# A change to a kernel

A Trainium2 kernel in Tile. Each change is traced through the code before it is run; then its result is given, and at the end why.

## The inputs

From the reference program:

~~~python
D_MODEL = 1024
BATCH = 1
SEQ = 1024
DEPTH = 1
N_META = 16
GRID_W = 64
HEAD_DIM = 128
N_Q_HEADS = 8
N_KV_HEADS = 2
Q_GROUP = N_Q_HEADS // N_KV_HEADS
Q_WIDTH = N_Q_HEADS * HEAD_DIM
KV_WIDTH = N_KV_HEADS * HEAD_DIM
RNN_WIDTH = D_MODEL
RNN_BLOCKS = 8
RNN_BLOCK = RNN_WIDTH // RNN_BLOCKS
CONV_W = 4
CONV_PAD_L = CONV_W // 2
CONV_PAD_R = CONV_W - 1 - CONV_PAD_L
RG_C = 8.0
ROPE_THETA = 10000.0
ROPE_AXIS_DIM = HEAD_DIM // 2
ROPE_PAIRS = ROPE_AXIS_DIM // 2
Q_BLOCK = 128
D_FF = ((8 * D_MODEL + 3 * 256 - 1) // (3 * 256)) * 256
IN_WIDTH = Q_WIDTH + 2 * KV_WIDTH + 2 * RNN_WIDTH + 2 * D_MODEL
EPS = 1e-6
kernel_name = 'hybrid_rglru_axial_gqa_encoder_block'
_drawn_inputs = setup_inputs
def setup_inputs(seed: int = 0) -> dict:
    key = jax.random.key(seed)
    ks = jax.random.split(key, 20)
    f32 = jnp.float32
    def nrm(k, shape, fan_in):
        return jax.random.normal(k, shape, f32) * (fan_in ** -0.5)
    x = jax.random.normal(ks[0], (BATCH, SEQ, D_MODEL), f32)
    meta_tokens = jax.random.normal(ks[1], (N_META, D_MODEL), f32)
    norm1_g = 1.0 + 0.05 * jax.random.normal(ks[2], (DEPTH, D_MODEL), f32)
    w_in = nrm(ks[3], (DEPTH, D_MODEL, IN_WIDTH), D_MODEL)
    conv_w = nrm(ks[4], (DEPTH, CONV_W, RNN_WIDTH), CONV_W)
    conv_b = 0.02 * jax.random.normal(ks[5], (DEPTH, RNN_WIDTH), f32)
    rg_wa = nrm(ks[6], (DEPTH, 2, RNN_BLOCKS, RNN_BLOCK, RNN_BLOCK), RNN_BLOCK)
    rg_ba = 0.02 * jax.random.normal(ks[7], (DEPTH, 2, RNN_WIDTH), f32)
    rg_wx = nrm(ks[8], (DEPTH, 2, RNN_BLOCKS, RNN_BLOCK, RNN_BLOCK), RNN_BLOCK)
    rg_bx = 0.02 * jax.random.normal(ks[9], (DEPTH, 2, RNN_WIDTH), f32)
    a_c = jax.random.uniform(ks[10], (DEPTH, 2, RNN_WIDTH), f32, 0.9, 0.999)
    s = a_c ** (1.0 / RG_C)
    rg_lambda = jnp.log(s) - jnp.log1p(-s)
    q_norm_g = 1.0 + 0.05 * jax.random.normal(ks[11], (DEPTH, HEAD_DIM), f32)
    k_norm_g = 1.0 + 0.05 * jax.random.normal(ks[12], (DEPTH, HEAD_DIM), f32)
    w_out = nrm(ks[13], (DEPTH, D_MODEL, D_MODEL), D_MODEL)
    norm2_g = 1.0 + 0.05 * jax.random.normal(ks[14], (DEPTH, D_MODEL), f32)
    w_ffn_in = nrm(ks[15], (DEPTH, D_MODEL, 2 * D_FF), D_MODEL)
    w_ffn_out = nrm(ks[16], (DEPTH, D_FF, D_MODEL), D_FF)
    return {'x': x, 'meta_tokens': meta_tokens, 'norm1_g': norm1_g, 'w_in': w_in,
            'conv_w': conv_w, 'conv_b': conv_b, 'rg_wa': rg_wa, 'rg_ba': rg_ba,
            'rg_wx': rg_wx, 'rg_bx': rg_bx, 'rg_lambda': rg_lambda,
            'q_norm_g': q_norm_g, 'k_norm_g': k_norm_g, 'w_out': w_out,
            'norm2_g': norm2_g, 'w_ffn_in': w_ffn_in, 'w_ffn_out': w_ffn_out}
def setup_inputs(seed=0):
    import zlib
    import numpy as np
    out = dict(_drawn_inputs(seed))
    spreads = {}
    factors = {'meta_tokens': 2.69, 'rg_ba': 41.979, 'rg_bx': 27.751, 'q_norm_g': 8.0, 'k_norm_g': 8.0}
    for name, (base, spread) in spreads.items():
        noise = np.random.default_rng([zlib.crc32(name.encode()), seed]).standard_normal(out[name].shape)
        drawn = base * np.exp(spread * noise) if base else spread * noise
        out[name] = __import__('jax').numpy.asarray(drawn.astype(out[name].dtype))
    for name, factor in factors.items():
        out[name] = (out[name] * factor).astype(out[name].dtype)
    return out
~~~

## The kernel

This version passes the check below. Parts that the changes do not touch are left out, as marked.

~~~python
import math
from contextlib import ExitStack
import concourse.bass as bass
import concourse.tile as tile
from concourse import mybir
from concourse._compat import with_exitstack
F32 = mybir.dt.float32
F32R = mybir.dt.float32r
F16 = mybir.dt.float16
BF16 = mybir.dt.bfloat16
AF = mybir.ActivationFunctionType
ALU = mybir.AluOpType
AX = mybir.AxisListType
ENG = mybir.EngineType
PSUM = bass.MemoryType.PSUM
D = 1024
T = 1024
NM = 16
NK = T + NM
HD = 128
NH = 8
NKV = 2
NB = 8
DFF = 2816
NF = DFF // 128
EPS = 1e-6
C0 = NM + 512
PG = 4 * C0
KC = 348
KLO = T + 128
KPAIR = KLO + T
COL_Q, COL_K, COL_XR, COL_GR, COL_GA, COL_GM = 0, 1024, 1536, 2560, 3584, 4608
N_PAGES = 15
N_T4 = 12
N_T2 = 10
N_EARLY = 3
@with_exitstack
def tile_hybrid_encoder_block(
    ctx: ExitStack,
    tc: tile.TileContext,
    x: bass.AP,
    meta_tokens: bass.AP,
    norm1_g: bass.AP,
    w_in: bass.AP,
    conv_w: bass.AP,
    conv_b: bass.AP,
    rg_wa: bass.AP,
    rg_ba: bass.AP,
    rg_wx: bass.AP,
    rg_bx: bass.AP,
    rg_lambda: bass.AP,
    q_norm_g: bass.AP,
    k_norm_g: bass.AP,
    w_out: bass.AP,
    norm2_g: bass.AP,
    w_ffn_in: bass.AP,
    w_ffn_out: bass.AP,
    ident_in: bass.AP,
    cos_in: bass.AP,
    sin_in: bass.AP,
    out: bass.AP,
):
    nc = tc.nc
    V, S, G, PE, SP = nc.vector, nc.scalar, nc.gpsimd, nc.tensor, nc.sync
    x = x[0]
    out = out[0]
    w_in = w_in[0]
    w_out = w_out[0]
    w_ffn_in = w_ffn_in[0]
    w_ffn_out = w_ffn_out[0]
    dram = ctx.enter_context(tc.tile_pool(name="dram", bufs=1, space=bass.MemoryType.DRAM))
    const = ctx.enter_context(tc.tile_pool(name="const", bufs=1))
    pages = ctx.enter_context(tc.tile_pool(name="pages", bufs=N_PAGES))
    small = ctx.enter_context(tc.tile_pool(name="small", bufs=4))
    rawp = ctx.enter_context(tc.tile_pool(name="rawp", bufs=3))
    small.tile([128, 24], F32, bufs=1, name="shift")
    def page(shape, dtype, name):
        return pages.tile(shape, dtype, tag="pg", name=name)
    def raw_tile(shape):
        return rawp.tile(shape, F32, tag="raw", name="raw")
    def f32(ap):
        return ap.bitcast(F32)
    def split(src, hi, lo, eng=None):
        S.activation(out=hi, in_=src, func=AF.Copy)
        (eng or V).tensor_tensor(out=lo, in0=src, in1=f32(hi), op=ALU.subtract)
    def mm3(ps, terms):
        n = len(terms)
        for k, (lh, ll, rh, rl) in enumerate(terms):
            PE.matmul(out=ps, lhsT=lh, rhs=rh, start=(k == 0), stop=False)
            PE.matmul(out=ps, lhsT=lh, rhs=rl, start=False, stop=False)
            PE.matmul(out=ps, lhsT=ll, rhs=rh, start=False, stop=(k == n - 1))
    ident = const.tile([128, 128], F32, name="ident")
    SP.dma_start(out=ident, in_=ident_in)
    ones = const.tile([1, 128], F32, name="ones")
    V.memset(ones, 1.0)
    mask = const.tile([1, 3 * KC - NK], F32, name="mask")
    V.memset(mask, -1e30)
    q_d = [dram.tile([HD, T], F32, name=f"q_d{h}") for h in range(NH)]
    rm_d = [dram.tile([128, T], F32, name=f"rm_d{b}") for b in range(NB)]
    mix_d = [dram.tile([4, 128, T], F32, name=f"mix_d{kh}") for kh in range(2)]
    def rstd(sq_sum, n, count, tag, scale=1.0):
        k = sq_sum.shape[1]
        v, sd, r, e = (small.tile([128, 4], F32, tag=tag + nm, name=tag + nm)[:n, :k] for nm in ("v", "s", "r", "e"))
        V.tensor_scalar(out=v, in0=sq_sum, scalar1=1.0 / count, scalar2=EPS, op0=ALU.mult, op1=ALU.add)
        S.activation(out=sd, in_=v, func=AF.Sqrt)
        V.reciprocal(out=r, in_=sd)
        V.tensor_tensor(out=e, in0=r, in1=r, op=ALU.mult)
        V.tensor_tensor(out=e, in0=e, in1=v, op=ALU.mult)
        V.tensor_scalar(out=e, in0=e, scalar1=-0.5 * scale, scalar2=1.5 * scale, op0=ALU.mult, op1=ALU.add)
        V.tensor_tensor(out=r, in0=r, in1=e, op=ALU.mult)
        return r
    def norm_rows(rows, n, gain, y):
        ss = small.tile([128, 1], F32, name="ss")
        S.activation(out=y, in_=rows, func=AF.Square, accum_out=ss[:n])
        r = rstd(ss[:n], n, D, "n")
        V.scalar_tensor_tensor(out=y, in0=rows, scalar=r, in1=gain[:n], op0=ALU.mult, op1=ALU.mult)
    def real(c):
        return NM if c == 0 else 0
    kv_pool = tc.tile_pool(name="kv", bufs=1)
    kvp = kv_pool.__enter__()
    kT = kvp.tile([128, 2, NKV, NK], F32R, name="kT")
    vt = kvp.tile([128, 9, 2, NKV * HD], F16, name="vt")
    undo = kvp.tile([128, 1], F32, name="undo")
    X = [[[None, None], [None, None]], [[None, None], [None, None]]]
# ... lines 125 to 128 left out
    def xs(hl, kk, c, a, b):
        return X[hl][kk // 4][c][:, kk % 4, a:b]
    psp = tc.tile_pool(name="ps0", bufs=1, space=PSUM)
    ps0 = psp.__enter__()
    def bank0(name):
        tag, bufs = ("bs", 4) if name in ("xT", "gate", "qTps") else ("bk", 4)
        return ps0.tile([128, 512], F32, tag=tag, bufs=bufs, name=name)
    def load_block(col, eng=None):
        raw = raw_tile([128, 8, 128])
        SP.dma_start(out=raw, in_=w_in[:, col:col + 128].rearrange("(k p) c -> p k c", p=128))
        w = page([128, 2, 8, 128], F32R, "wblk")
        split(raw, w[:, 0], w[:, 1], eng)
        return w
    def feat_project(ps, w, c, a, b):
        mm3(ps, [(w[:, 0, kk], w[:, 1, kk], xs(0, kk, c, a, b), xs(1, kk, c, a, b)) for kk in range(8)])
    REAL = [(0, NM, C0, 0), (1, 0, 512, 512)]
    ALL = [(0, 0, C0 // 2, 0), (0, C0 // 2, C0, C0 // 2), (1, 0, 512, C0)]
    def project(name, w, chunks):
        for c, a, e, o in chunks:
            ps = bank0(name)
            feat_project(ps[:, 0:e - a], w, c, a, e)
            yield ps[:, 0:e - a], o, e - a
    p1a_pool = tc.tile_pool(name="p1a", bufs=2)
    pa = p1a_pool.__enter__()
    g1b = pa.tile([128, D], F32, bufs=1, name="g1b")
    qgb = pa.tile([128, HD], F32, bufs=1, name="qgb")
    kgb = pa.tile([128, HD], F32, bufs=1, name="kgb")
    rope = page([128, 2, 8, HD], F32, "rope")
    cosT, sinT = rope[:, 0], rope[:, 1]
    vm = pa.tile([128, NKV * HD], F32, bufs=1, name="vm")
    xt = {}
    slots = []
    def load_x(t):
        if not slots:
            p = page([128, 2, D], F32, "xp")
            slots.extend([p[:, 0], p[:, 1]])
        d = slots.pop(0)
        if t == "m":
            xt[t] = d[:NM]
            SP.dma_start(out=xt[t], in_=meta_tokens)
        else:
            xt[t] = d
            SP.dma_start(out=d, in_=x[128 * t:128 * t + 128])
    def load_group(col, js=range(4), eng=None):
        gp = []
        for j in js:
            raw = raw_tile([128, 2, 512])
            SP.dma_start(out=raw, in_=w_in[256 * j:256 * j + 256, col:col + 512].rearrange("(k p) c -> p k c", p=128))
            w = page([128, 2, 2, 512], F32R, "wgrp")
            split(raw, w[:, :, 0], w[:, :, 1], eng)
            gp.append(w)
        return gp
    def norm1_rows(t):
        y = pa.tile([128, D], F32, name="y")
        n = NM if t == "m" else 128
        norm_rows(xt.pop(t), n, g1b, y[:n])
        return t, y
    def norm1_T(t, y):
        n, c, o = (NM, 0, 0) if t == "m" else (128, t // 4, real(t // 4) + 128 * (t % 4))
        for kh in range(2):
            ps = bank0("xT")
            for k in range(4):
                PE.transpose(out=ps[:, n * k:n * k + n], in_=y[:n, 512 * kh + 128 * k:512 * kh + 128 * k + 128], identity=ident[:n, :n])
            src = ps[:, 0:4 * n].rearrange("p (k t) -> p k t", k=4)
            split(src, X[0][kh][c][:, :, o:o + n], X[1][kh][c][:, :, o:o + n])
    def nat_project(ps, w, c, o):
        mm3(ps, [(xs(0, kk, c, o, o + 128), xs(1, kk, c, o, o + 128), w[kk // 2][:, kk % 2, 0], w[kk // 2][:, kk % 2, 1]) for kk in range(8)])
    def swap_terms(dst, src, sn, nh):
        s4 = src.rearrange("p h (a f i) -> p h a f i", a=2, f=2)
        d4 = dst.rearrange("p h (a f i) -> p h a f i", a=2, f=2)
        n4 = sn.rearrange("p (a f i) -> p a f i", a=2, f=2)
        for f in range(2):
            V.tensor_tensor(
                out=d4[:, :, :, f], in0=s4[:, :, :, 1 - f],
                in1=n4[:, :, f].unsqueeze(1).to_broadcast([128, nh, 2, 32]), op=ALU.mult,
            )
    def head_norm_rope(ps, n, nh, gain, t, scale):
        src = ps.rearrange("p (h d) -> p h d", h=nh)
        sq = pa.tile([128, HD], F32, name="sq")
        ss = small.tile([128, 4], F32, name="hs")
        for h in range(nh):
            S.activation(out=sq[:n], in_=src[:, h], func=AF.Square, accum_out=ss[:n, h:h + 1])
        r = rstd(ss[:n, :nh], n, HD, "h", scale)
        qn = pa.tile([128, 4, HD], F32, bufs=3, name="qn")
        for h in range(nh):
# ... lines 214 to 216 left out
        qs = pa.tile([128, 4, HD], F32, name="qs")
        swap_terms(qs[:, :nh], qn[:, :nh], sinT[:, t], nh)
        V.tensor_tensor(out=qn[:, :nh], in0=qn[:, :nh], in1=cosT[:, t].unsqueeze(1).to_broadcast([128, nh, HD]), op=ALU.mult)
        V.tensor_tensor(out=qn[:, :nh], in0=qn[:, :nh], in1=qs[:, :nh], op=ALU.add)
        return qn
    def emit_kv(t, w):
        c, o, n = (0, 0, NM) if t == "m" else (t // 4, real(t // 4) + 128 * (t % 4), 128)
        ps = bank0("kvps")
        nat_project(ps, w, c, o)
        if t == "m":
            S.activation(out=vm[:NM], in_=ps[:NM, 256:512], func=AF.Copy)
        else:
            S.activation(out=vf[:, t], in_=ps[:, 256:512], func=AF.Copy)
        return head_norm_rope(ps[:n, 0:256], n, NKV, kgb, t, 1.0)
    def emit_kT(t, kn):
        n, o = (NM, T) if t == "m" else (128, 128 * t)
        ps = bank0("kTps")
        for h in range(NKV):
            PE.transpose(out=ps[:, n * h:n * h + n], in_=kn[:n, h], identity=ident[:n, :n])
        split(ps[:, 0:NKV * n].rearrange("p (h t) -> p h t", h=NKV), kT[:, 0, :, o:o + n], kT[:, 1, :, o:o + n])
    def emit_q(t, w):
        ps = bank0("qps")
        nat_project(ps, w, t // 4, real(t // 4) + 128 * (t % 4))
        return head_norm_rope(ps, 128, 4, qgb, t, HD ** -0.5)
    def emit_qT(t, g, qn):
        ps = bank0("qTps")
        for h in range(4):
            PE.transpose(out=ps[:, 128 * h:128 * h + 128], in_=qn[:, h], identity=ident)
        st = pa.tile([128, 4, 128], F32, name="qst")
        S.activation(out=st, in_=ps.rearrange("p (h t) -> p h t", h=4), func=AF.Copy)
        for h in range(4):
            SP.dma_start(out=q_d[4 * g + h][:, 128 * t:128 * t + 128], in_=st[:, h])
    warm = small.tile([128, 1], F32, bufs=1, name="warm")
    V.memset(warm, 1.0)
    S.activation(out=warm, in_=warm, func=AF.Sqrt)
    load_x(0)
    SP.dma_start(out=g1b, in_=norm1_g.to_broadcast([128, D]))
    ys = [norm1_rows(0)]
    wkv = load_group(COL_K, [0])
    load_x(1)
    wkv += load_group(COL_K, [1], G)
    norm1_T(*ys.pop(0))
    ys.append(norm1_rows(1))
    wkv += load_group(COL_K, [2])
    wkv += load_group(COL_K, [3])
    norm1_T(*ys.pop(0))
    SP.dma_start(out=kgb, in_=k_norm_g.to_broadcast([128, HD]))
    SP.dma_start(out=cosT, in_=cos_in)
    SP.dma_start(out=sinT, in_=sin_in)
    SP.dma_start(out=qgb, in_=q_norm_g.to_broadcast([128, HD]))
    vf = pa.tile([128, 8, NKV * HD], F32, bufs=1, name="vf")
    ready = []
    def flush(lag):
        while len(ready) > lag:
            fn, *a = ready.pop(0)
            fn(*a)
    for t in list(range(8)) + ["m"]:
# ... lines 274 to 276 left out
        if t == 2:
            load_x("m")
            norm1_T(*norm1_rows("m"))
        ready.append((emit_kT, t, emit_kv(t, wkv)))
        flush(2)
    rows = pa.tile([88, 128], F32, bufs=1, name="rows")
    SP.dma_start(out=rows[0:16], in_=rg_ba[0].rearrange("r (b c) -> (r b) c", c=128))
    SP.dma_start(out=rows[16:32], in_=rg_bx[0].rearrange("r (b c) -> (r b) c", c=128))
    SP.dma_start(out=rows[32:48], in_=rg_lambda[0].rearrange("r (b c) -> (r b) c", c=128))
    SP.dma_start(out=rows[48:80], in_=conv_w[0].rearrange("j (b c) -> (j b) c", c=128))
    SP.dma_start(out=rows[80:88], in_=conv_b.rearrange("o (b c) -> (o b) c", c=128))
    cst = const.tile([128, 88], F32, name="cst")
    cL = const.tile([128, 16], F32, name="cL")
    ncL = const.tile([128, 16], F32, name="ncL")
    def emit_consts():
        ps = bank0("cps")
        PE.transpose(out=ps[:, 0:88], in_=rows, identity=ident[:88, :88])
        V.tensor_copy(out=cst, in_=ps[:, 0:88])
        lam = cst[:, 32:48]
        ng = const.tile([128, 16], F32, name="ng")
        z = const.tile([128, 16], F32, name="z")
        w = const.tile([128, 16], F32, name="lw")
        w2 = const.tile([128, 16], F32, name="lw2")
        acc = const.tile([128, 16], F32, name="lacc")
        V.tensor_scalar(out=ng, in0=lam, scalar1=-1.0, scalar2=None, op0=ALU.mult)
        V.tensor_tensor(out=z, in0=lam, in1=ng, op=ALU.min)
        S.activation(out=z, in_=z, func=AF.Exp)
        V.tensor_scalar(out=w, in0=z, scalar1=2.0, scalar2=None, op0=ALU.add)
        V.reciprocal(out=w, in_=w)
        V.tensor_tensor(out=w, in0=w, in1=z, op=ALU.mult)
        V.tensor_tensor(out=w2, in0=w, in1=w, op=ALU.mult)
        V.tensor_scalar(out=acc, in0=w2, scalar1=1.0 / 17, scalar2=1.0 / 15, op0=ALU.mult, op1=ALU.add)
# ... lines 309 to 311 left out
        V.tensor_tensor(out=acc, in0=acc, in1=w, op=ALU.mult)
        V.tensor_scalar(out=ng, in0=ng, scalar1=0.0, scalar2=None, op0=ALU.max)
        V.scalar_tensor_tensor(out=acc, in0=acc, scalar=2.0, in1=ng, op0=ALU.mult, op1=ALU.add)
        V.tensor_scalar(out=cL, in0=acc, scalar1=8.0, scalar2=None, op0=ALU.mult)
        V.tensor_scalar(out=ncL, in0=acc, scalar1=-8.0, scalar2=None, op0=ALU.mult)
    def emit_v():
        mx = small.tile([128, 2], F32, bufs=1, name="mx")
        V.memset(mx, 0.0)
        V.tensor_reduce(out=mx[:, 0:1], in_=vf, axis=AX.XY, op=ALU.max, apply_absolute_value=True)
        V.tensor_reduce(out=mx[:NM, 1:2], in_=vm[:NM], axis=AX.X, op=ALU.max, apply_absolute_value=True)
        m1 = small.tile([128, 1], F32, bufs=1, name="m1")
        V.tensor_tensor(out=m1, in0=mx[:, 0:1], in1=mx[:, 1:2], op=ALU.max)
        ma = small.tile([128, 1], F32, bufs=1, name="ma")
        G.partition_all_reduce(ma, m1, 128, bass.bass_isa.ReduceOp.absmax)
        V.tensor_scalar(out=ma, in0=ma, scalar1=1e-30, scalar2=None, op0=ALU.max)
        V.tensor_scalar(out=undo, in0=ma, scalar1=2.0 ** -29, scalar2=None, op0=ALU.mult)
        V.tensor_scalar(out=m1, in0=ma, scalar1=2.0 ** -14, scalar2=None, op0=ALU.mult)
        vsc = small.tile([128, 1], F32, bufs=1, name="vsc")
        V.reciprocal(out=vsc, in_=m1)
        V.memset(vt[:, 8], 0.0)
        S.activation(out=vt[:, 0:8, 0], in_=vf, func=AF.Copy, scale=vsc)
        V.scalar_tensor_tensor(out=vt[:, 0:8, 1], in0=vf, scalar=vsc, in1=vt[:, 0:8, 0], op0=ALU.mult, op1=ALU.subtract)
        for p in (0, 32):
            S.activation(out=vt[p:p + NM, 8, 0], in_=vm[:NM], func=AF.Copy, scale=vsc[:NM])
        V.scalar_tensor_tensor(out=vt[64:64 + NM, 8, 0], in0=vm[:NM], scalar=vsc[:NM], in1=vt[:NM, 8, 0], op0=ALU.mult, op1=ALU.subtract)
# ... lines 337 to 346 left out
    def next_block():
        while cols and len(loaded) < 3:
            loaded.append(load_block(cols.pop(0)))
        return loaded.pop(0)
# ... lines 351 to 353 left out
    p1b_pool = tc.tile_pool(name="p1b", bufs=1, reuse_waits="tile")
    pb = p1b_pool.__enter__()
    def load_gates(b):
        raw = pb.tile([128, 2, 2, 128], F32, name="graw")
        SP.dma_start(out=raw[:, :, 0], in_=rg_wa[0][:, b].rearrange("r c d -> c r d"))
        SP.dma_start(out=raw[:, :, 1], in_=rg_wx[0][:, b].rearrange("r c d -> c r d"))
        w = pb.tile([128, 2, 2, 2, 128], F32R, name="gw")
        split(raw, w[:, 0], w[:, 1])
        return w
    def xr_project(b, parts):
        xp = pb.tile([128, NK + 3], F32, name="xrp")
        G.memset(xp[:, 0:2], 0.0)
        G.memset(xp[:, NK + 2:NK + 3], 0.0)
        for ps, o, n in parts:
            S.activation(out=xp[:, 2 + o:2 + o + n], in_=ps, func=AF.Copy)
        xc = pb.tile([128, NK], F32, bufs=2, name="xc")
        S.activation(out=xc, in_=xp[:, 0:NK], func=AF.Identity, scale=cst[:, 48 + b:49 + b], bias=cst[:, 80 + b:81 + b])
# ... lines 371 to 374 left out
        xh = pb.tile([128, 2, NK], F32R, name="xch")
        split(xc, xh[:, 0], xh[:, 1])
        return xc, xh
    def gm_project(b, w):
        sg = pb.tile([128, T], F32, name="sg")
        for ps, o, n in project("gm", w, REAL):
            S.activation(out=sg[:, o:o + n], in_=ps, func=AF.Sigmoid)
        return sg
    def gr_project(b, w, sg, tg):
        for ps, o, n in project("gr", w, REAL):
            t = tg[:, o:o + n]
            S.activation(out=t, in_=ps, func=AF.Square)
            V.tensor_scalar(out=t, in0=t, scalar1=0.044715, scalar2=1.0, op0=ALU.mult, op1=ALU.add)
            V.tensor_tensor(out=t, in0=t, in1=ps, op=ALU.mult)
            S.activation(out=t, in_=t, func=AF.Tanh, scale=math.sqrt(2.0 / math.pi))
            V.scalar_tensor_tensor(out=t, in0=t, scalar=1.0, in1=ps, op0=ALU.add, op1=ALU.mult)
            V.scalar_tensor_tensor(out=t, in0=t, scalar=0.5, in1=sg[:, o:o + n], op0=ALU.mult, op1=ALU.mult)
            yield
    def gates(b, gw, xh):
        ri = []
        for r in range(2):
            p = page([128, 2, NK], F32, "ri")
            ri.append(p)
            for kind in range(2):
                wh, wl = gw[:, 0, r, kind], gw[:, 1, r, kind]
                bias = cst[:, 16 * kind + 8 * r + b:16 * kind + 8 * r + b + 1]
                for c, a, e, o in ALL if r == 0 else REAL:
                    ps = bank0("gate")[:, 0:e - a]
                    a = o if r == 0 else NM + o
                    e = a + ps.shape[1]
                    mm3(ps, [(wh, wl, xh[:, 0, a:e], xh[:, 1, a:e])])
                    S.activation(out=p[:, kind, a:e], in_=ps, func=AF.Sigmoid, bias=bias)
        return ri
    def decays(b, ri, xc):
        aa = page([128, 2, NK], F32, "aa")
        for r in range(2):
            p = ri[r]
            lo = 0 if r == 0 else NM
            rr, ii = p[:, 0, lo:NK], p[:, 1, lo:NK]
            a1, a2 = aa[:, r, lo:NK], pb.tile([128, NK], F32, name="a2")[:, lo:NK]
            cc = slice(8 * r + b, 8 * r + b + 1)
            S.activation(out=a1, in_=rr, func=AF.Exp, scale=ncL[:, cc])
            S.activation(out=a2, in_=a1, func=AF.Square)
            S.activation(out=rr, in_=rr, func=AF.Tanh, scale=cL[:, cc])
            V.scalar_tensor_tensor(out=rr, in0=a2, scalar=1.0, in1=rr, op0=ALU.add, op1=ALU.mult)
            V.tensor_tensor(out=ii, in0=ii, in1=xc[:, lo:NK], op=ALU.mult)
        return aa
    def scans(b, ri, aa, tg):
        for r in range(2):
            rr = ri[r][:, 0, (0 if r == 0 else NM):NK]
            S.activation(out=rr, in_=rr, func=AF.Sqrt)
        for r in range(2):
            p = ri[r]
            lo = 0 if r == 0 else NM
            rr, ii, a1 = p[:, 0, lo:NK], p[:, 1, lo:NK], aa[:, r, lo:NK]
            V.tensor_tensor(out=ii, in0=ii, in1=rr, op=ALU.mult)
# ... lines 431 to 434 left out
        V.tensor_tensor(out=hf, in0=hf, in1=hb, op=ALU.add)
        V.tensor_tensor(out=hf, in0=hf, in1=tg, op=ALU.mult)
        SP.dma_start(out=rm_d[b], in_=hf)
    def load_head(h):
        raw = raw_tile([128, T])
        SP.dma_start(out=raw, in_=q_d[h])
        q = page([128, 2, T], F32R, "qh")
        split(raw, q[:, 0], q[:, 1], G)
        return q
    gw = load_gates(0)
    conv = xr_project(0, xr0)
    for b in range(NB):
        sg = gm_project(b, next_block())
        tg = pb.tile([128, T], F32, name="tg")
        gr = gr_project(b, next_block(), sg, tg)
        next(gr)
        ri = gates(b, gw, conv[1])
        w = next_block()
        if b + 1 < NB:
            gw = load_gates(b + 1)
        next(gr)
        aa = decays(b, ri, conv[0])
        if b + 1 < NB:
            conv = xr_project(b + 1, project("xr", w, ALL))
        else:
            q = load_head(0)
        scans(b, ri, aa, tg)
    def gate(dst, ps):
        S.activation(out=dst, in_=ps, func=AF.Tanh, scale=0.5)
        G.tensor_scalar(out=dst, in0=dst, scalar1=1.0, scalar2=undo, op0=ALU.add, op1=ALU.mult)
    ga0 = page([128, 2, T], F32, "gar")
    SP.dma_start(out=ga0[:, 1], in_=rm_d[0])
    w_ga = next_block()
    for ps, o, n in project("ga", w, REAL):
# ... lines 469 to 471 left out
    p2_pool = tc.tile_pool(name="p2", bufs=2, reuse_waits="tile")
    p2 = p2_pool.__enter__()
    psp = tc.tile_pool(name="ps2", bufs=1, space=PSUM, reuse_waits="tile")
    ps2 = psp.__enter__()
    def fill_bank(name):
        return ps2.tile([128, 512], F32, tag="fill", bufs=2, name=name)
    SB = [ps2.tile([128, 3, 512], F32, name=f"S{i}") for i in range(2)]
    PP = [p2.tile([128, KPAIR], F16, bufs=1, name=f"PP{i}") for i in range(4)]
# ... lines 480 to 482 left out
    PT = {}
    def emit_scores(h, i, q):
# ... lines 485 to 489 left out
        if n < 2:
            PE.matmul(out=s[:, 2, NK - 2 * KC:KC], lhsT=ones, rhs=mask, start=True, stop=True)
        for j in range(3):
            a, e = KC * j, min(KC * j + KC, NK)
            qs = slice(128 * i, 128 * i + 128)
            mm3(s[:, j, 0:e - a], [(q[:, 0, qs], q[:, 1, qs], kT[:, 0, kv, a:e], kT[:, 1, kv, a:e])])
        nm = small.tile([128, 1], F32, name="nm")
        V.tensor_reduce(out=nm, in_=s[:, :, 0:KC], axis=AX.XY, op=ALU.max, negate=True)
        p = p2.tile([128, 3, KC], F32, name="p")
        den = small.tile([128, 1], F32, name="den")
        S.activation(out=p, in_=s[:, :, 0:KC], func=AF.Exp, bias=nm, accum_out=den)
        r = small.tile([128, 1], F32, name="pr")
        V.tensor_scalar(out=den, in0=den, scalar1=2.0 ** -14, scalar2=None, op0=ALU.mult)
        V.reciprocal(out=r, in_=den)
        pf = p.rearrange("p j k -> p (j k)")[:, 0:NK]
        S.activation(out=pair[:, 0:NK], in_=pf, func=AF.Copy, scale=r)
        S.activation(out=pair[:, T + 64:T + 64 + NM], in_=pf[:, T:NK], func=AF.Copy, scale=r)
        for a, e, o in ((0, T, KLO), (T, NK, T + 32)):
            V.scalar_tensor_tensor(out=pair[:, o:o + e - a], in0=pf[:, a:e], scalar=r, in1=pair[:, a:e], op0=ALU.mult, op1=ALU.subtract)
        if i % 2 == 0:
            PT[h, i // 2] = p2.tile([128, 17, 256], F16, name="PT")
# ... lines 511 to 513 left out
    def emit_pv(h, u, gar):
        kv = h // 4
        pt = PT.pop((h, u))
        ps = fill_bank("pv")[:, 0:256]
        vs = slice(HD * kv, HD * kv + HD)
        terms = [(j, 0, j) for j in range(9)] + [(j, 0, 9 + j) for j in range(8)] + [(j, 1, j) for j in range(8)]
        for n, (j, hl, m) in enumerate(terms):
            PE.matmul(out=ps, lhsT=vt[:, j, hl, vs], rhs=pt[:, m], start=(n == 0), stop=(n == len(terms) - 1))
        c = slice(256 * u, 256 * u + 256)
        V.tensor_tensor(out=gar[:, 0, c], in0=gar[:, 0, c], in1=ps, op=ALU.mult)
        G.tensor_tensor(out=gar[:, 1, c], in0=gar[:, 0, c], in1=gar[:, 1, c], op=ALU.add)
# ... lines 525 to 527 left out
        if h < NH - 1 or u == 3:
            SP.dma_start(out=mix_d[h // 4][h % 4, :, cs], in_=gar[:, 1, cs])
        else:
            split(gar[:, 1, cs], M[0][1][0][:, 3], M[1][1][0][:, 3])
    def load_gar(h):
        g = page([128, 2, T], F32, "gar")
        SP.dma_start(out=g[:, 1], in_=rm_d[h])
        return g
    def ga_steps(w, gar):
        for c in range(2):
            ps = fill_bank("gap")
            a = real(c)
            for k4 in range(4):
                for kk in (2 * k4, 2 * k4 + 1):
                    lh, ll, rh, rl = w[:, 0, kk], w[:, 1, kk], xs(0, kk, c, a, a + 512), xs(1, kk, c, a, a + 512)
                    PE.matmul(out=ps, lhsT=lh, rhs=rh, start=(kk == 0), stop=False)
                    PE.matmul(out=ps, lhsT=lh, rhs=rl, start=False, stop=False)
                    PE.matmul(out=ps, lhsT=ll, rhs=rh, start=False, stop=(kk == 7))
                if k4 == 3:
                    gate(gar[:, 0, 512 * c:512 * c + 512], ps)
                yield
    M = [[[None, None], [None, None]], [[None, None], [None, None]]]
    def load_mix(kh, c, eng=None):
        for hl in range(2):
            M[hl][kh][c] = page([128, 4, 512], F32R, f"M{hl}{kh}{c}")
        for k in range(0, 4, 2):
            n = 1 if kh and not c and k else 2
            raw = raw_tile([128, 2, 512])[:, 0:n]
            SP.dma_start(out=raw, in_=mix_d[kh][k:k + n, :, 512 * c:512 * c + 512].rearrange("h d t -> d h t"))
            split(raw, M[0][kh][c][:, k:k + n], M[1][kh][c][:, k:k + n], eng)
    wo = {}
    def load_wout(j, n):
        raw = raw_tile([128, 2, 512])
        SP.dma_start(out=raw, in_=w_out[256 * j:256 * j + 256, 512 * n:512 * n + 512].rearrange("(k p) c -> p k c", p=128))
        wo[j, n] = page([128, 2, 2, 512], F32R, "wo")
        split(raw, wo[j, n][:, :, 0], wo[j, n][:, :, 1], G)
    hres = {}
    def load_h(c, alloc, js=range(2)):
        for j in js:
            p = alloc([128, 2, D], F32, "h")
            for i in range(2):
                t = 4 * c + 2 * j + i
                hres[t] = p[:, i]
                SP.dma_start(out=hres[t], in_=x[128 * t:128 * t + 128])
    def out_half(t, n, kh, ps):
        c, o = t // 4, 128 * (t % 4)
        for j in range(2):
            w = wo[2 * kh + j, n]
            for k in range(2):
                lh, ll = (M[hl][kh][c][:, 2 * j + k, o:o + 128] for hl in range(2))
                PE.matmul(out=ps, lhsT=lh, rhs=w[:, k, 0], start=(j == 0 and k == 0), stop=False)
                PE.matmul(out=ps, lhsT=lh, rhs=w[:, k, 1], start=False, stop=False)
                PE.matmul(out=ps, lhsT=ll, rhs=w[:, k, 0], start=False, stop=(j == 1 and k == 1))
            if j == 1:
                hs = hres[t][:, 512 * n:512 * n + 512]
                V.tensor_tensor(out=hs, in0=hs, in1=ps, op=ALU.add)
            yield
    def out_steps():
        for n in range(2):
            for t in range(4):
                yield from out_half(t, n, 0, fill_bank("oph"))
    pend = []
    gar = {0: ga0, 1: load_gar(1)}
# ... lines 591 to 602 left out
    for h in range(NH):
        for i in range(8):
# ... lines 605 to 615 left out
                steps = out_steps()
            if i % 2 == 1:
                if len(pend) > 1:
                    u = pend.pop(0)
                    emit_pv(*u, gar[u[0]])
                pend.append((h, i // 2))
            for _ in range(2 if h == 0 and i < 3 else 1):
                next(steps, None)
        q = q_n
    for _ in steps:
        pass
    load_mix(0, 1)
    for k in range(4):
        if k % 2 == 0 and pend:
            u = pend.pop(0)
            emit_pv(*u, gar[u[0]])
        for _ in out_half(k, 0, 1, SB[k // 3][:, k % 3]):
            pass
    load_mix(1, 1)
    p2_pool.__exit__(None, None, None)
    psp.__exit__(None, None, None)
    kv_pool.__exit__(None, None, None)
    p3_pool = tc.tile_pool(name="p3", bufs=1, reuse_waits="tile")
    p3 = p3_pool.__enter__()
    psp = tc.tile_pool(name="ps3", bufs=1, space=PSUM, reuse_waits="tile")
    ps3 = psp.__enter__()
    def bank(name):
        return ps3.tile([128, 512], F32, tag="bk", bufs=8, name=name)
    def t4(shape, dtype, name):
        return p3.tile(shape, dtype, tag="t4", bufs=N_T4, name=name)
    def t2(name):
        return p3.tile([128, 512], F32, tag="t2", bufs=N_T2, name=name)
    g2b = t4([128, D], F32, "g2b")
    SP.dma_start(out=g2b, in_=norm2_g.to_broadcast([128, D]))
    HB = {}
    def hb(name):
        if name not in HB:
            HB[name] = [page([128, 4, 512], F32R, f"{name}{hl}") for hl in range(2)]
        return HB[name]
    h_d = [dram.tile([128, D], F32, name=f"h_d{t}") for t in range(8)]
    def norm2_rows(t):
        y = t4([128, D], F32, "y2")
        norm_rows(hres[t], 128, g2b, y)
        SP.dma_start(out=h_d[t], in_=hres[t])
        return y
    def hn_T(t, y):
        ps = []
        for kh in range(2):
            p = bank("hT")
            for k in range(4):
                kk = 4 * kh + k
                PE.transpose(out=p[:, 128 * k:128 * k + 128], in_=y[:, 128 * kk:128 * kk + 128], identity=ident)
            ps.append(p.rearrange("p (k t) -> p k t", k=4))
        return ps
    def put(nm, t, src, eng=None):
        o = slice(128 * (t % 4), 128 * (t % 4) + 128)
        hi, lo = hb(nm)
        split(src, hi[:, :, o], lo[:, :, o], eng)
    def norm2_lower(t, y):
        for nm, p in zip(("B11", "B21"), hn_T(t, y)):
            put(nm, t, p)
    def norm2_upper(t, y):
        b12, b22 = hn_T(t, y)
        o = slice(128 * (t % 4), 128 * (t % 4) + 128)
        def tmp(name):
            return t2(name).rearrange("p (k t) -> p k t", k=4)
        def whole(nm):
            b = tmp("whole")
            hi, lo = hb(nm)
            G.tensor_tensor(out=b, in0=f32(hi)[:, :, o], in1=f32(lo)[:, :, o], op=ALU.add)
            return b
        c1, c4 = whole("B11"), whole("B21")
        c22 = tmp("c22")
        S.activation(out=c22, in_=b22, func=AF.Copy)
        V.tensor_tensor(out=c1, in0=b12, in1=c1, op=ALU.subtract)
        c2 = tmp("c2")
        V.tensor_tensor(out=c2, in0=c22, in1=c1, op=ALU.subtract)
        c3 = tmp("c3")
        V.tensor_tensor(out=c3, in0=c22, in1=b12, op=ALU.subtract)
        G.tensor_tensor(out=c4, in0=c4, in1=c2, op=ALU.subtract)
        put("T2", t, c2)
        put("T3", t, c3)
        yield
        put("T1", t, c1)
        put("T4", t, c4, G)
        put("B22", t, c22)
    def out_tile(t, n, kh):
        for _ in out_half(t, n, kh, bank("ops")):
            pass
    for t in range(4, 8):
        hres[t] = t4([128, D], F32, "h")
        SP.dma_start(out=hres[t], in_=x[128 * t:128 * t + 128])
    ys = {}
    for t in range(4):
        out_tile(t, 1, 1)
        ys[t] = norm2_rows(t)
    for t in range(4, 8):
        out_tile(t, 0, 0)
    W = {}
    NFP = NF // 2
    act_d = [dram.tile([7, 128, 512], F32, name=f"act_d{j}") for j in range(NFP)]
    wot_d = [dram.tile([4, 128, 512], F32, name=f"wot_d{j}") for j in range(NFP)]
    def wsplit(f, nm, src, eng=None):
        w = t4([128, 2, 512], F32R, "w" + nm)
        split(src, w[:, 0], w[:, 1], eng)
        W[f, nm] = w
    def load_win(col):
        r = raw_tile([128, 8, 128])
        SP.dma_start(out=r, in_=w_ffn_in[:, col:col + 128].rearrange("(k p) c -> p k c", p=128))
        r = r.rearrange("p k c -> p (k c)")
        return r[:, 0:512], r[:, 512:1024]
    def prep_early(f):
        for nm, a in zip(("A11", "A12"), load_win(128 * f)):
            wsplit(f, nm, a, G)
    def prep(f):
        a11, a12 = load_win(128 * f)
        a21, a22 = load_win(DFF + 128 * f)
        if f >= N_EARLY:
            wsplit(f, "A11", a11)
            yield
            wsplit(f, "A12", a12)
            yield
        s1 = t2("s1")
        V.tensor_tensor(out=s1, in0=a21, in1=a22, op=ALU.add)
        s2 = t2("s2")
        V.tensor_tensor(out=s2, in0=s1, in1=a11, op=ALU.subtract)
        wsplit(f, "S2", s2)
        yield
        s3 = t2("s3")
        V.tensor_tensor(out=s3, in0=a11, in1=a21, op=ALU.subtract)
        wsplit(f, "S3", s3)
        yield
        wsplit(f, "S1", s1)
        yield
        wsplit(f, "A22", a22)
        yield
        s4 = t2("s4")
        V.tensor_tensor(out=s4, in0=a12, in1=s2, op=ALU.subtract)
        wsplit(f, "S4", s4)
        yield
    def product(f, wn, bn):
        ps = bank(wn + bn)
        w, (bh, bl) = W.pop((f, wn)), hb(bn)
        for k in range(4):
            lh, ll = (w[:, hl, 128 * k:128 * k + 128] for hl in range(2))
            PE.matmul(out=ps, lhsT=lh, rhs=bh[:, k], start=k == 0, stop=False)
            PE.matmul(out=ps, lhsT=lh, rhs=bl[:, k], start=False, stop=False)
            PE.matmul(out=ps, lhsT=ll, rhs=bh[:, k], start=False, stop=k == 3)
        return ps
    def add(o, a, b):
        V.tensor_tensor(out=o, in0=a, in1=b, op=ALU.add)
    act = {}
    stores = []
    p1s = {}
    def early(f):
        ps = product(f, "A11", "B11")
        p1s[f] = t2("p1")
        S.activation(out=p1s[f], in_=ps, func=AF.Copy)
        yield
        ps = product(f, "A12", "B21")
        act[f] = t4([128, 2, 512], F32, "act")
        add(act[f][:, 0], p1s[f], ps)
        S.activation(out=act[f][:, 0], in_=act[f][:, 0], func=AF.Silu)
        yield
    def ffn_in(f):
        if f not in act:
            yield from early(f)
        ps = product(f, "S2", "T2")
        u2 = p1s.pop(f)
        add(u2, u2, ps)
        yield
        ps = product(f, "S3", "T3")
        u3 = t2("u3")
        add(u3, u2, ps)
        yield
        ps = product(f, "S1", "T1")
        c22 = t2("c22f")
        add(c22, u3, ps)
        add(u2, u2, ps)
        yield
        ps = product(f, "A22", "T4")
        add(u3, u3, ps)
        V.tensor_tensor(out=act[f][:, 0], in0=act[f][:, 0], in1=u3, op=ALU.mult)
        yield
        ps = product(f, "S4", "B22")
        add(u2, u2, ps)
        S.activation(out=act[f][:, 1], in_=u2, func=AF.Silu)
        V.tensor_tensor(out=act[f][:, 1], in0=act[f][:, 1], in1=c22, op=ALU.mult)
        yield
    def flush_stores():
        while stores:
            d, s = stores.pop(0)
            SP.dma_start(out=d, in_=s)
    def act_sums(j):
        p, q = act.pop(2 * j), act.pop(2 * j + 1)
        s = [t2("as") for _ in range(4)]
        G.tensor_tensor(out=s[0], in0=p[:, 1], in1=q[:, 1], op=ALU.add)
        G.tensor_tensor(out=s[1], in0=s[0], in1=p[:, 0], op=ALU.subtract)
        G.tensor_tensor(out=s[2], in0=p[:, 0], in1=p[:, 1], op=ALU.subtract)
        G.tensor_tensor(out=s[3], in0=q[:, 0], in1=s[1], op=ALU.subtract)
        stores.extend((act_d[j][i], a) for i, a in enumerate((p[:, 0], q[:, 0], q[:, 1], *s)))
    def wout_sums(j):
        r = []
        for f in (2 * j, 2 * j + 1):
            w = raw_tile([128, D])
            SP.dma_start(out=w, in_=w_ffn_out[128 * f:128 * f + 128])
            r += [w[:, 0:512], w[:, 512:1024]]
        s = [t2("bs") for _ in range(4)]
        G.tensor_tensor(out=s[0], in0=r[1], in1=r[0], op=ALU.subtract)
        G.tensor_tensor(out=s[1], in0=r[3], in1=s[0], op=ALU.subtract)
        G.tensor_tensor(out=s[2], in0=r[3], in1=r[1], op=ALU.subtract)
        G.tensor_tensor(out=s[3], in0=r[2], in1=s[1], op=ALU.subtract)
        stores.extend((wot_d[j][i], a) for i, a in enumerate(s))
    preps = {}
    def step_prep(f, n=1):
        if f >= NF:
            return
        if f not in preps:
            preps[f] = prep(f)
        for _ in range(n):
            next(preps[f], None)
    for t in range(4):
        out_tile(4 + t, 1, 0)
        norm2_lower(t, ys.pop(t))
    upper = {}
    for t in range(4, 8):
        for n in range(2):
            out_tile(t, n, 1)
        ys[t] = norm2_rows(t)
        if t < 6:
            prep_early(t - 4)
        else:
            upper[t - 2] = norm2_upper(t - 2, ys.pop(t - 2))
            next(upper[t - 2])
    def run(g):
        for _ in g:
            pass
    run(early(0))
    prep_early(2)
    run(upper[4])
    upper[6] = norm2_upper(6, ys.pop(6))
    next(upper[6])
    run(upper[5])
    run(early(1))
    step_prep(0, 1)
    run(upper[6])
    upper[7] = norm2_upper(7, ys.pop(7))
    next(upper[7])
    run(early(2))
    step_prep(0, 1)
    run(upper[7])
    step_prep(0, 5)
    for f in range(NF):
        for n, _ in enumerate(ffn_in(f)):
            step_prep(f + 1)
            if n == 3:
                flush_stores()
        step_prep(f + 1, 7)
        if f % 2:
            act_sums(f // 2)
        else:
            wout_sums(f // 2)
    flush_stores()
    AS = {"A11": 0, "A12": 1, "A22": 2, "S1": 3, "S2": 4, "S3": 5, "S4": 6}
    BS = {"T1": 0, "T2": 1, "T3": 2, "T4": 3}
    def load_pair(an, bn, j):
        r = t4([128, 2, 512], F32, "pr")
        SP.dma_start(out=r[:, 0], in_=act_d[j][AS[an]])
        if bn in BS:
            src = wot_d[j][BS[bn]]
        else:
            f, n = 2 * j + (bn[1] == "2"), int(bn[2] == "2")
            src = w_ffn_out[128 * f:128 * f + 128, 512 * n:512 * n + 512]
        SP.dma_start(out=r[:, 1], in_=src)
        w = page([128, 2, 2, 512], F32R, "pw")
        split(r, w[:, 0], w[:, 1])
        return w
    seq = [("A11", "B11"), ("S2", "T2"), ("A12", "B21"), ("S3", "T3"), ("S1", "T1"), ("A22", "T4"), ("S4", "B22")]
    chunks = [(i, j) for i in range(7) for j in range(NFP)]
    pairs = {}
    AHEAD = 6
    P1, U2, U3, HX = {}, {}, {}, {}
    def load_hx(q):
        hx = page([128, 4, 512], F32, "hx")
        for t in range(4):
            HX[q, t] = hx[:, t]
            SP.dma_start(out=HX[q, t], in_=h_d[4 * (q // 2) + t][:, 512 * (q % 2):512 * (q % 2) + 512])
    def store_out(q, t, src):
        r = 128 * (4 * (q // 2) + t)
        SP.dma_start(out=out[r:r + 128, 512 * (q % 2):512 * (q % 2) + 512], in_=src)
    for c in chunks[:AHEAD]:
        pairs[c] = load_pair(*seq[c[0]][:2], c[1])
    for n, (i, j) in enumerate(chunks):
        if n + AHEAD < len(chunks):
            c = chunks[n + AHEAD]
            pairs[c] = load_pair(*seq[c[0]][:2], c[1])
        w = pairs.pop((i, j))
        if j == 0:
            banks = [bank("po") for _ in range(4)]
# ... lines 915 to 918 left out
        for t in range(4):
            lh, ll = (w[:, hl, 0, 128 * t:128 * t + 128] for hl in range(2))
            PE.matmul(out=banks[t], lhsT=lh, rhs=w[:, 0, 1], start=j == 0, stop=False)
            PE.matmul(out=banks[t], lhsT=lh, rhs=w[:, 1, 1], start=False, stop=False)
            PE.matmul(out=banks[t], lhsT=ll, rhs=w[:, 0, 1], start=False, stop=j == NFP - 1)
        q = {2: 0, 4: 3, 5: 2, 6: 1}.get(i)
        if j == 2 and q is not None:
            load_hx(q)
            if i == 5:
# ... lines 928 to 932 left out
        if j == NFP - 1:
            for t in range(4):
                ps = banks[t]
                if i == 0:
                    S.activation(out=p1[:, t], in_=ps, func=AF.Copy)
                elif i == 1:
                    u2 = page([128, 4, 512], F32, "u2o") if t == 0 else u2
                    add(u2[:, t], p1[:, t], ps)
                elif i == 2:
# ... lines 942 to 945 left out
                elif i == 4:
                    add(HX[q, t], HX[q, t], u3[:, t])
                    add(HX[q, t], HX[q, t], ps)
                    add(u2[:, t], u2[:, t], ps)
                else:
                    add(HX[q, t], HX[q, t], ps)
                if q is not None:
                    store_out(q, t, HX[q, t])
    p3_pool.__exit__(None, None, None)
    psp.__exit__(None, None, None)
_INS = [
# ... lines 957 to 959 left out
_OUTS = [((1, 1024, 1024), "float32")]
# ... lines 961 to 974 left out
def kernel(**inputs):
# ... lines 976 to 982 left out
    for name, a in [(n, inputs[n]) for n in _INS] + list(_constants().items()):
        a = _np.ascontiguousarray(a)
        arrays[f"in_{name}_dram"] = a
        args.append(nc.dram_tensor(f"in_{name}_dram", a.shape, _mybir.dt.from_np(a.dtype), kind="ExternalInput").ap())
    for i, (shape, dtype) in enumerate(_OUTS):
        dt = _mybir.dt.from_np(_np.dtype(dtype))
        args.append(nc.dram_tensor(f"out_{i}_dram", shape, dt, kind="ExternalOutput").ap())
# ... lines 990 to 995 left out
~~~

## The check

Each version is built for the chip and then run in the instruction-level simulator with its race detector on. The run must end, and the outputs must be finite and agree with the reference within bounds. A version can fail by a data race, a semaphore race, a deadlock, NaN or inf, wrong values, a read of memory that it has not written, or a refusal by the build. The simulator fills memory that was never written with NaN and refuses most reads of bytes that still belong to an earlier tile. Tile gives a tile its slot at its first write; tiles of one tag take their slots in the order in which the code first writes them, while other ready work may be reordered; a deadlock over slots is found when the kernel is built.

## Change 1, to the kernel above

~~~diff
--- before.py
+++ after.py
@@ -33,7 +33,7 @@
 N_PAGES = 15
 N_T4 = 12
 N_T2 = 10
-N_EARLY = 3
+N_EARLY = 4
 @with_exitstack
 def tile_hybrid_encoder_block(
     ctx: ExitStack,
@@ -658,6 +658,23 @@
         norm_rows(hres[t], 128, g2b, y)
         SP.dma_start(out=h_d[t], in_=hres[t])
         return y
+    def norm2_steps(t, ys):
+        ys[t] = y = t4([128, D], F32, "y2")
+        ss = small.tile([128, 1], F32, name="ss")
+        S.activation(out=y, in_=hres[t], func=AF.Square, accum_out=ss)
+        yield
+        v, sd, r, e = (small.tile([128, 4], F32, tag="n" + nm, name="n" + nm)[:, 0:1] for nm in ("v", "s", "r", "e"))
+        V.tensor_scalar(out=v, in0=ss, scalar1=1.0 / D, scalar2=EPS, op0=ALU.mult, op1=ALU.add)
+        S.activation(out=sd, in_=v, func=AF.Sqrt)
+        yield
+        V.reciprocal(out=r, in_=sd)
+        V.tensor_tensor(out=e, in0=r, in1=r, op=ALU.mult)
+        V.tensor_tensor(out=e, in0=e, in1=v, op=ALU.mult)
+        V.tensor_scalar(out=e, in0=e, scalar1=-0.5, scalar2=1.5, op0=ALU.mult, op1=ALU.add)
+        V.tensor_tensor(out=r, in0=r, in1=e, op=ALU.mult)
+        V.scalar_tensor_tensor(out=y, in0=hres[t], scalar=r, in1=g2b, op0=ALU.mult, op1=ALU.mult)
+        SP.dma_start(out=h_d[t], in_=hres[t])
+        yield
     def hn_T(t, y):
         ps = []
         for kh in range(2):
@@ -674,17 +691,20 @@
     def norm2_lower(t, y):
         for nm, p in zip(("B11", "B21"), hn_T(t, y)):
             put(nm, t, p)
-    def norm2_upper(t, y):
-        b12, b22 = hn_T(t, y)
+    def tmp(name):
+        return t2(name).rearrange("p (k t) -> p k t", k=4)
+    def wholes(t):
         o = slice(128 * (t % 4), 128 * (t % 4) + 128)
-        def tmp(name):
-            return t2(name).rearrange("p (k t) -> p k t", k=4)
-        def whole(nm):
+        r = []
+        for nm in ("B11", "B21"):
             b = tmp("whole")
             hi, lo = hb(nm)
             G.tensor_tensor(out=b, in0=f32(hi)[:, :, o], in1=f32(lo)[:, :, o], op=ALU.add)
-            return b
-        c1, c4 = whole("B11"), whole("B21")
+            r.append(b)
+        return r
+    def norm2_upper(t, bb, ps):
+        b12, b22 = ps
+        c1, c4 = bb
         c22 = tmp("c22")
         S.activation(out=c22, in_=b22, func=AF.Copy)
         V.tensor_tensor(out=c1, in0=b12, in1=c1, op=ALU.subtract)
@@ -692,13 +712,16 @@
         V.tensor_tensor(out=c2, in0=c22, in1=c1, op=ALU.subtract)
         c3 = tmp("c3")
         V.tensor_tensor(out=c3, in0=c22, in1=b12, op=ALU.subtract)
-        G.tensor_tensor(out=c4, in0=c4, in1=c2, op=ALU.subtract)
         put("T2", t, c2)
         put("T3", t, c3)
+        G.tensor_tensor(out=c4, in0=c4, in1=c2, op=ALU.subtract)
         yield
         put("T1", t, c1)
+        yield
         put("T4", t, c4, G)
-        put("B22", t, c22)
+        yield
+        put("B22", t, c22, G)
+        yield
     def out_tile(t, n, kh):
         for _ in out_half(t, n, kh, bank("ops")):
             pass
@@ -724,9 +747,10 @@
         SP.dma_start(out=r, in_=w_ffn_in[:, col:col + 128].rearrange("(k p) c -> p k c", p=128))
         r = r.rearrange("p k c -> p (k c)")
         return r[:, 0:512], r[:, 512:1024]
-    def prep_early(f):
+    def prep_early(f, eng=None):
         for nm, a in zip(("A11", "A12"), load_win(128 * f)):
-            wsplit(f, nm, a, G)
+            wsplit(f, nm, a, eng)
+            yield
     def prep(f):
         a11, a12 = load_win(128 * f)
         a21, a22 = load_win(DFF + 128 * f)
@@ -834,37 +858,64 @@
             preps[f] = prep(f)
         for _ in range(n):
             next(preps[f], None)
-    for t in range(4):
-        out_tile(4 + t, 1, 0)
-        norm2_lower(t, ys.pop(t))
-    upper = {}
-    for t in range(4, 8):
-        for n in range(2):
-            out_tile(t, n, 1)
-        ys[t] = norm2_rows(t)
-        if t < 6:
-            prep_early(t - 4)
-        else:
-            upper[t - 2] = norm2_upper(t - 2, ys.pop(t - 2))
-            next(upper[t - 2])
-    def run(g):
-        for _ in g:
-            pass
-    run(early(0))
-    prep_early(2)
-    run(upper[4])
-    upper[6] = norm2_upper(6, ys.pop(6))
-    next(upper[6])
-    run(upper[5])
-    run(early(1))
-    step_prep(0, 1)
-    run(upper[6])
-    upper[7] = norm2_upper(7, ys.pop(7))
-    next(upper[7])
-    run(early(2))
-    step_prep(0, 1)
-    run(upper[7])
-    step_prep(0, 5)
+    def run(g, n=99):
+        for _ in range(n):
+            if next(g, g) is g:
+                break
+    with tc.manual_schedule(engines={ENG.PE, ENG.DVE, ENG.Activation, ENG.Pool}):
+        for t in range(4):
+            out_tile(4 + t, 1, 0)
+            norm2_lower(t, ys.pop(t))
+        up, bb, rows = {}, {}, {}
+        for t in (4, 5):
+            for n in range(2):
+                out_tile(t, n, 1)
+            run(norm2_steps(t, ys))
+            run(prep_early(t - 4, G))
+        for t in (6, 7):
+            bb[t - 2] = wholes(t - 2)
+            out_tile(t, 0, 1)
+            up[t - 2] = norm2_upper(t - 2, bb[t - 2], hn_T(t - 2, ys.pop(t - 2)))
+            run(up[t - 2], 1)
+            out_tile(t, 1, 1)
+            rows[t] = norm2_steps(t, ys)
+            if t == 6:
+                run(rows[t])
+        bb[6] = wholes(6)
+        e = [early(f) for f in range(N_EARLY)]
+        run(rows[7], 1)
+        run(e[0], 1)
+        run(up[4], 1)
+        run(rows[7], 1)
+        run(up[5], 1)
+        run(up[4], 1)
+        run(rows[7], 1)
+        ps6 = hn_T(6, ys.pop(6))
+        bb[7] = wholes(7)
+        run(e[0])
+        up[6] = norm2_upper(6, bb[6], ps6)
+        run(up[6], 1)
+        run(prep_early(2, G))
+        run(up[4])
+        ps7 = hn_T(7, ys.pop(7))
+        run(e[1], 1)
+        run(up[6], 1)
+        run(up[5])
+        up[7] = norm2_upper(7, bb[7], ps7)
+        run(up[7], 1)
+        run(e[1])
+        run(up[7], 1)
+        run(prep_early(3))
+        step_prep(0, 1)
+        run(e[2], 1)
+        run(up[6])
+        run(e[2])
+        step_prep(0, 1)
+        run(up[7])
+        run(e[3], 1)
+        step_prep(0, 2)
+        run(e[3])
+        step_prep(0, 1)
     for f in range(NF):
         for n, _ in enumerate(ffn_in(f)):
             step_prep(f + 1)
~~~

### Trace

1. The diff, in order:
   - `N_EARLY = 4`: one more f whose A11/A12 are split early (tag "t4") and one more "t2" tile "p1" and "t4" tile "act" held across the handover.
   - `norm2_steps`: norm2 as a three-step generator; "y2" in "t4", `small` tags "ss", "nv", "ns", "nr", "ne".
   - `tmp` and `wholes` hoisted; `wholes(t)` writes two "t2" tiles ahead of `norm2_upper`.
   - `norm2_upper(t, bb, ps)`: takes tiles and banks made earlier; now yields after T2/T3, T1, T4 and B22; the B22 subtract moves to Pool.
   - `prep_early` becomes a generator with an `eng` argument.
   - The prologue is rewritten inside `tc.manual_schedule(engines={PE, DVE, Activation, Pool})`, with a bounded `run`.

2. `run(g, n)`: `if next(g, g) is g: break`. The generators yield None, so each call advances at most n yields. `run(up[4], 1)` is therefore exactly one step: step 1 ends after the T2, T3 puts and the c4 subtract; step 2 is T1; step 3 is T4; step 4 is B22.

3. Does `norm2_steps` compute the same norm? v = ss/D + EPS, sd = sqrt(v), r = 1/sd, e = r·r·v, e = 1.5 − 0.5e, r = r·e, y = rows·r·gain. This is `rstd` with scale 1. y first receives the Square, and is then overwritten, as in `norm_rows`. `ys[t]` is set in the first step, ahead of `ys.pop(6)` and `ys.pop(7)`. The values agree.

4. Pool operands: `put("B22", t, c22, G)` reads the "t2" tile c22 and a page, both SBUF, so the rule that GpSimd cannot touch PSUM, as the Trainium skill's PSUM page states it, is kept. `G` in `wholes` also reads pages only.

5. "t4", 12 slots. Before the block: g2b, h4–h7, y0–y3 make 9. After the lower transposes 5 remain. y4, then w×2, y5, w×2 peak at no more than 11 even counting h4 and h5. From then on h4, h5, y4 and y5 leave. Later: acts 0–3 plus five W tiles of f=0 make 9; at f=1, one W tile is popped by each `product` before the next is added; at f=2, acts 0–3 (two awaiting `flush_stores`) plus 5 or 6 W tiles make about 10. This fits.

6. Pages, 15 slots. At `run(up[4], 1)` in the t=6 trip: B11 and B21 hold 4, T2 and T3 add 4, `M[*][1][1]` hold 2, and `wo[2..3, 0..1]` hold 4: 14. T1 is first written after the last `out_tile`, when M and wo are done. This closes with one slot spare.

7. PSUM, 8 banks: `hn_T` takes two banks. `ps6` stays until step 1 of `up[6]`, with e[0]'s second product in between; `ps7` comes after it. At most a handful are live, so no shortage.

8. "t2", `bufs=N_T2`, 10 slots. Is holding `wholes` early affordable? Counting live tiles by first write and last read:
   - t=6: `bb[4]` 2 (c1, c4). Step 1 of `up[4]` adds c22, c2, c3: 5; c2 and c3 die after it: 3.
   - t=7: `bb[5]` makes 5; step 1 of `up[5]` peaks at 8, then 6.
   - `bb[6] = wholes(6)`: 8.
   - `run(e[0], 1)`: `p1s[f] = t2("p1")`: 9. It lives until `u2 = p1s.pop(f)` in `ffn_in(0)`.
   - `run(up[4], 1)`: T1 read, c1 of 4 dies: 8. `run(up[5], 1)`: c1 of 5 dies: 7. `run(up[4], 1)`: T4, c4 of 4 dies: 6.
   - `bb[7] = wholes(7)`: 8. `run(e[0])` takes only a "t4" act.
   - `run(up[6], 1)`: c22 makes 9, c2 makes 10, c3 needs an eleventh.

9. The eight held before that step are p1 of 0, c22 of 4, c4 of 5, c22 of 5, c1 and c4 of 6, c1 and c4 of 7. Each has a reader still to come: `run(up[4])` (B22), `run(up[5])` (T4, B22) and the later steps of `up[6]` and `up[7]` are all written below. c1 of 6 is updated in place, so it frees nothing.

10. Can any slot come back before c3 is written? c3 is a DVE instruction: `V.tensor_tensor(out=c3, in0=c22, in1=b12, ...)`.
    - c2 of 6 is freed by its T2 split, whose low half is on DVE, written after c3, and by the Pool c4 subtract.
    - c22 of 4 is freed by `put("B22", t, c22, G)`: an Activation copy and a Pool subtract. On Activation, the T3 copy `split(c3, ...)` of `up[6]` stands before that copy and needs c3.
    - c4 of 5 needs the T4 copy on Activation, also behind the T3 copy.
    - p1 of 0 needs `ffn_in(0)`, far later on DVE.
    
    So DVE waits for a slot, Activation waits for c3, and every release is behind one of them.

11. Could the scheduler hoist the B22 copy of 4 ahead? It would be ready work that frees a slot. But the block names all four compute engines in `tc.manual_schedule`, which by its name and argument keeps their written order. Under written order the cycle holds on every schedule. Before the change no such block stood here and `run(upper[4])` ran before `norm2_upper(6, ...)`, so the peak stayed lower.

12. Remaining: raw tiles (3 slots): `prep(0)` holds two and starts after `prep_early(3)`, so it fits. Prep steps 1+1+2+1 = 5 cover S2, S3, S1, A22, S4 before `ffn_in(0)`. The hi and lo reads by `wholes(6)` and `wholes(7)` follow `norm2_lower(2)` and `norm2_lower(3)`, which write those columns.

13. Weighing: values, pages, banks and "t4" stand. The "t2" tag needs 11 slots where `N_T2 = 10`, with the releasing instructions behind the blocked ones on DVE and Activation. The forecast is a slot deadlock, found when the kernel is built; the one uncertainty is how strictly the manual block fixes order.

Verdict before the run: it deadlocks (chance of passing: 10 in 100).

### Result

The version deadlocked.

~~~text
DeadlockException: Deadlock detected!
Tile raw_8315 (needed by I-8316, InstDMACopy from kernel.py::747) is waiting for a slot of tag 'raw' (without tag= or offset=, a tile's tag is its name) of pool 'rawp' (bufs=3); all of that tag's slots are held by raw_8232, raw_8305, raw_8313.
Tile c3_8225 (needed by I-8226, InstTensorTensor from kernel.py::714) is waiting for a slot of tag 't2' of pool 'p3' (bufs=10); all of that tag's slots are held by c22_8045, c22_8119, c22_8220, c2_8223, p1_8165, whole_8093, whole_8145, whole_8147, whole_8200, whole_8202.
If the tiles on a line above must be live at the same time, raise bufs= for their tag or give some of them another tag.
  line 1041, in kernel: with _tile.TileContext(nc) as tc:
~~~

## Trying a fix

Steps 8 to 10 found it: `c3_8225` of 6 is the eleventh "t2" tile over the ten named holders, `c22_8045` of 4 among them. The repair is to write that tile's last reader, `run(up[4])`, before `up[6]`. The flush at `n == 3` hides the same overrun at f=1.

~~~diff
--- before.py
+++ after.py
@@ -894,8 +894,8 @@
         bb[7] = wholes(7)
         run(e[0])
+        run(up[4])
         up[6] = norm2_upper(6, bb[6], ps6)
         run(up[6], 1)
         run(prep_early(2, G))
-        run(up[4])
         ps7 = hn_T(7, ys.pop(7))
         run(e[1], 1)
@@ -920,5 +920,5 @@
         for n, _ in enumerate(ffn_in(f)):
             step_prep(f + 1)
-            if n == 3:
+            if n == 0:
                 flush_stores()
         step_prep(f + 1, 7)
~~~

With c22 of 4 gone, seven "t2" tiles precede step 1 of `up[6]`; c22, c2 and c3 make exactly ten, and later peaks in the block are nine. At f=1 three p1, four "bs", s1, s2, u3 and s3 made eleven; flushing at `n == 0` lets the "bs" tiles go before u3. The two B22 pages come earlier but still total fourteen. The remaining risk is a zero margin at c3, or a fault hidden behind it; a pass is likely. Chance of passing: 84 in 100.

The patched version passed the check.

The build now orders every tile and the check passes; the patched version was not run on a chip. Moving `run(up[4])` cures the shortage with `wholes(7)` still early, and gives up only the later place of the B22 step. Writing `wholes(7)` after step 1 of `up[6]` is another place by the count. At f=1 the count of eleven holds in written order, but that it would stop the build is not shown: outside the manual block, ready stores may be reordered. The flush hunk, untested alone, is not proven to be needed. It cannot free a slot for c3, since no store in `stores` reads any of the ten holders.

## Why change 1 failed

The rule comes from the message: a tile waits while all slots of its tag are held. Here every release stands behind the waiting write on DVE, or on Activation behind the T3 copy, which needs c3. That the block keeps that order is likely, since the deadlock agrees with it. The starting kernel ran `run(upper[4])` before `norm2_upper(6, ...)`, peaking at nine "t2" tiles in this part of the code.

On a chip. The build stops while the instructions are being ordered, so no program exists and nothing reaches a chip.

The trace in hindsight. Steps 8 to 10 decided it, and they hold. Step 11 rested on a guess that `tc.manual_schedule` keeps the written order; the deadlock agrees with that guess. Step 12 found raw to fit: `prep_early(3)` one and `prep(0)` two make three. The message's raw wait adds the tile of the stalled `prep_early(2, G)`, likely a consequence, since that split's Activation copy is behind the T3 copy of `up[6]`. The patched version keeps those loads in the same order, and its pass agrees with steps 5 to 7, which found that "t4", pages and PSUM fit. One detail of step 8 is wrong: p1 of 0 does not end at `u2 = p1s.pop(f)` but lives on as u2 through `ffn_in(0)`. This changes no count in the block.

To carry over. When a change interleaves generators by hand under a manual schedule, count the live tiles of each tag at every step in written order. Where the count passes the slots, check that every remaining use of some held tile can run without the waiting write: on an engine kept in written order, it must stand ahead of that write and of the instructions that need it.
